# A change to a kernel

A Trainium2 kernel in raw Bass for eight cores. Each change is traced through the code before it is run; then its result is given, and at the end why.

## The reference

~~~python
import math
import jax, jax.numpy as jnp
from jax import lax
import numpy as np
D_MODEL = 2048
BATCH = 4
SEQ = 8192
DEPTH = 1
CHUNK = 64
N_META = 16
Q_BLOCK = 128
N_DIFF_HEADS = 4
DIFF_HEAD_DIM = 128
DIFF_WIDTH = N_DIFF_HEADS * 2 * DIFF_HEAD_DIM
N_FOX_HEADS = 8
FOX_HEAD_DIM = 128
FOX_WIDTH = N_FOX_HEADS * FOX_HEAD_DIM
D_FF = -(-8 * D_MODEL // (3 * 256)) * 256
RMS_EPS = 1e-6
SUBLN_EPS = 1e-5
SPLIT_SIZES = [DIFF_WIDTH, DIFF_WIDTH, DIFF_WIDTH, FOX_WIDTH, FOX_WIDTH, FOX_WIDTH,
               N_FOX_HEADS, D_MODEL, D_MODEL]
SPLIT_OFFSETS = np.cumsum(SPLIT_SIZES)[:-1].tolist()
N_IN_COLS = int(sum(SPLIT_SIZES))
kernel_name = "hybrid_diffattn_fox_gated_block"
def _rms_norm(x, g, eps):
    xf = x.astype(jnp.float32)
    y = xf * lax.rsqrt(jnp.mean(xf * xf, axis=-1, keepdims=True) + eps)
    return (y * g.astype(jnp.float32)).astype(x.dtype)
def _chunk_id(pos):
    return jnp.where(pos < N_META, 0, 1 + (pos - N_META) // CHUNK)
def _alibi_slopes(n):
    return jnp.asarray([2.0 ** (-8.0 * (i + 1) / n) for i in range(n)], dtype=jnp.float32)
def _diff_attention(q, k, v, lam, slopes, pos):
    b, l = q.shape[0], q.shape[1]
    n_blk = l // Q_BLOCK
    key_chunk = _chunk_id(pos)
    q_blk = jnp.moveaxis(q.reshape(b, n_blk, Q_BLOCK, N_DIFF_HEADS, 2, DIFF_HEAD_DIM), 1, 0)
    pos_blk = pos.reshape(n_blk, Q_BLOCK)
    scale = DIFF_HEAD_DIM ** -0.5
    def one_block(args):
        qi, pi = args
        s = jnp.einsum("bqhcd,bkhcd->bhcqk", qi, k).astype(jnp.float32) * scale
        dist = jnp.abs(pi[:, None] - pos[None, :]).astype(jnp.float32)
        s = s - slopes[:, None, None, None] * dist
        visible = key_chunk[None, :] <= _chunk_id(pi)[:, None]
        p = jax.nn.softmax(jnp.where(visible, s, -jnp.inf), axis=-1)
        w = p[:, :, 0] - lam * p[:, :, 1]
        return jnp.einsum("bhqk,bkhe->bqhe", w.astype(v.dtype), v)
    o = lax.map(one_block, (q_blk, pos_blk))
    return jnp.moveaxis(o, 0, 1).reshape(b, l, N_DIFF_HEADS, 2 * DIFF_HEAD_DIM)
def _forgetting_attention(q, k, v, log_f, pos):
    b, l = q.shape[0], q.shape[1]
    n_blk = l // Q_BLOCK
    cum = jnp.moveaxis(jnp.cumsum(log_f, axis=1), 2, 1)
    q_blk = jnp.moveaxis(q.reshape(b, n_blk, Q_BLOCK, N_FOX_HEADS, FOX_HEAD_DIM), 1, 0)
    c_blk = jnp.moveaxis(cum.reshape(b, N_FOX_HEADS, n_blk, Q_BLOCK), 2, 0)
    pos_blk = pos.reshape(n_blk, Q_BLOCK)
    scale = FOX_HEAD_DIM ** -0.5
    def one_block(args):
        qi, ci, pi = args
        s = (jnp.einsum("bqhd,bkhd->bhqk", qi, k).astype(jnp.float32) * scale
             + (ci[:, :, :, None] - cum[:, :, None, :]))
        visible = pos[None, :] <= pi[:, None]
        p = jax.nn.softmax(jnp.where(visible, s, -jnp.inf), axis=-1)
        return jnp.einsum("bhqk,bkhd->bqhd", p.astype(v.dtype), v)
    o = lax.map(one_block, (q_blk, c_blk, pos_blk))
    return jnp.moveaxis(o, 0, 1).reshape(b, l, N_FOX_HEADS * FOX_HEAD_DIM)
def _hybrid_layer(h, pos, slopes, lambda_init, g_mix, w_in, lambda_q1, lambda_k1, lambda_q2,
                  lambda_k2, g_subln, b_f, w_branch_a, w_branch_f, w_out, g_ffn, w_gate,
                  w_up, w_down):
    b, l, _ = h.shape
    u = _rms_norm(h, g_mix, RMS_EPS)
    z = u @ w_in
    qa, ka, va, qf, kf, vf, zf, za_gate, zf_gate = jnp.split(z, SPLIT_OFFSETS, axis=-1)
    lam = (jnp.exp(jnp.sum(lambda_q1.astype(jnp.float32) * lambda_k1.astype(jnp.float32)))
           - jnp.exp(jnp.sum(lambda_q2.astype(jnp.float32) * lambda_k2.astype(jnp.float32)))
           + lambda_init)
    oa = _diff_attention(qa.reshape(b, l, N_DIFF_HEADS, 2, DIFF_HEAD_DIM),
                         ka.reshape(b, l, N_DIFF_HEADS, 2, DIFF_HEAD_DIM),
                         va.reshape(b, l, N_DIFF_HEADS, 2 * DIFF_HEAD_DIM),
                         lam, slopes, pos)
    oa = (_rms_norm(oa, g_subln, SUBLN_EPS) * (1.0 - lambda_init)).reshape(b, l, DIFF_WIDTH)
    log_f = jax.nn.log_sigmoid(zf.astype(jnp.float32) + b_f.astype(jnp.float32))
    of = _forgetting_attention(qf.reshape(b, l, N_FOX_HEADS, FOX_HEAD_DIM),
                               kf.reshape(b, l, N_FOX_HEADS, FOX_HEAD_DIM),
                               vf.reshape(b, l, N_FOX_HEADS, FOX_HEAD_DIM),
                               log_f, pos)
    merged = jax.nn.sigmoid(za_gate) * (oa @ w_branch_a) + jax.nn.sigmoid(zf_gate) * (of @ w_branch_f)
    h = h + merged @ w_out
    v2 = _rms_norm(h, g_ffn, RMS_EPS)
    h = h + (jax.nn.silu(v2 @ w_gate) * (v2 @ w_up)) @ w_down
    return h
def setup_inputs(seed: int = 0) -> dict:
    key = jax.random.key(seed)
    ks = jax.random.split(key, 20)
    f32 = jnp.float32
    def nrm(k, shape, scale):
        return jax.random.normal(k, shape, f32) * scale
    return {
        "x": nrm(ks[0], (BATCH, SEQ, D_MODEL), 1.0),
        "meta": nrm(ks[1], (N_META, D_MODEL), 1.0),
        "g_mix": 1.0 + nrm(ks[2], (DEPTH, D_MODEL), 0.02),
        "w_in": nrm(ks[3], (DEPTH, D_MODEL, N_IN_COLS), D_MODEL ** -0.5),
        "lambda_q1": nrm(ks[4], (DEPTH, DIFF_HEAD_DIM), 0.1),
        "lambda_k1": nrm(ks[5], (DEPTH, DIFF_HEAD_DIM), 0.1),
        "lambda_q2": nrm(ks[6], (DEPTH, DIFF_HEAD_DIM), 0.1),
        "lambda_k2": nrm(ks[7], (DEPTH, DIFF_HEAD_DIM), 0.1),
        "g_subln": 1.0 + nrm(ks[8], (DEPTH, 2 * DIFF_HEAD_DIM), 0.02),
        "b_f": jax.random.uniform(ks[9], (DEPTH, N_FOX_HEADS), f32, 1.0, 4.0),
        "w_branch_a": nrm(ks[10], (DEPTH, DIFF_WIDTH, D_MODEL), DIFF_WIDTH ** -0.5),
        "w_branch_f": nrm(ks[11], (DEPTH, FOX_WIDTH, D_MODEL), FOX_WIDTH ** -0.5),
        "w_out": nrm(ks[12], (DEPTH, D_MODEL, D_MODEL), D_MODEL ** -0.5),
        "g_ffn": 1.0 + nrm(ks[13], (DEPTH, D_MODEL), 0.02),
        "w_gate": nrm(ks[14], (DEPTH, D_MODEL, D_FF), D_MODEL ** -0.5),
        "w_up": nrm(ks[15], (DEPTH, D_MODEL, D_FF), D_MODEL ** -0.5),
        "w_down": nrm(ks[16], (DEPTH, D_FF, D_MODEL), D_FF ** -0.5),
        "g_final": 1.0 + nrm(ks[17], (D_MODEL,), 0.02),
    }
def reference(x, meta, g_mix, w_in, lambda_q1, lambda_k1, lambda_q2, lambda_k2, g_subln, b_f,
              w_branch_a, w_branch_f, w_out, g_ffn, w_gate, w_up, w_down, g_final):
    b, s, _ = x.shape
    l_real = s + N_META
    l_pad = -(-l_real // Q_BLOCK) * Q_BLOCK
    h = jnp.concatenate([jnp.broadcast_to(meta[None].astype(x.dtype), (b, N_META, D_MODEL)), x], axis=1)
    h = jnp.pad(h, ((0, 0), (0, l_pad - l_real), (0, 0)))
    pos = jnp.arange(l_pad, dtype=jnp.int32)
    slopes = _alibi_slopes(N_DIFF_HEADS)
    for i in range(DEPTH):
        lambda_init = 0.8 - 0.6 * math.exp(-0.3 * i)
        h = _hybrid_layer(h, pos, slopes, lambda_init, g_mix[i], w_in[i], lambda_q1[i],
                          lambda_k1[i], lambda_q2[i], lambda_k2[i], g_subln[i], b_f[i],
                          w_branch_a[i], w_branch_f[i], w_out[i], g_ffn[i], w_gate[i],
                          w_up[i], w_down[i])
    h = _rms_norm(h, g_final, RMS_EPS)
    return h[:, N_META:N_META + s]
~~~

## The kernel

This version passes the check below. Parts that the changes do not touch are left out, as marked.

~~~python
import numpy as np
from contextlib import ExitStack
import concourse.bass as bass
import concourse.mybir as mybir
from concourse.bass_utils import run_bass_kernel_spmd
F32 = mybir.dt.float32
BF16 = mybir.dt.bfloat16
AF = mybir.ActivationFunctionType
ALU = mybir.AluOpType
N_DMA_SEMS = 48
N_SW_SEMS = 16
class Sched:
# ... lines 13 to 22 left out
    def add(self, eng, fn, reads=(), writes=(), dma=False):
        oid = len(self.ops)
        reads = list(reads) + ["__all__"]
# ... lines 26 to 55 left out
        op = {"eng": eng, "fn": fn, "deps": keep, "dma": dma, "signal": False,
              "seq": None, "dsem": None, "dval": None}
# ... lines 58 to 82 left out
    def emit(self, stack):
        nc = self.nc
        esem = {e: stack.enter_context(nc.semaphore("es_" + e)) for e in self.ENGS}
        dsem = [stack.enter_context(nc.semaphore("ds_%d" % i)) for i in range(N_DMA_SEMS)]
# ... lines 87 to 94 left out
        def stream(ename, eng):
            waited = {}
            def wait_for(d):
                od = ops[d]
                if od["dma"]:
                    key = ("d", od["dsem"])
                    val = od["dval"]
                    sem = dsem[od["dsem"]]
                else:
                    key = ("e", od["eng"])
                    val = od["seq"]
                    sem = esem[od["eng"]]
                if waited.get(key, 0) >= val:
                    return
                waited[key] = val
                eng.wait_ge(sem, val)
            for op in ops:
# ... lines 112 to 115 left out
                if op["dma"]:
                    prev = op["dval"] - 16
                    key = ("d", op["dsem"])
                    if prev > 0 and waited.get(key, 0) < prev:
                        waited[key] = prev
                        eng.wait_ge(dsem[op["dsem"]], prev)
# ... lines 122 to 131 left out
        def _(eng):
            stream("sp", eng)
        @block.scalar
        def _(eng):
            stream("act", eng)
        @block.vector
        def _(eng):
            stream("dve", eng)
        @block.gpsimd
        def _(eng):
            stream("pool", eng)
        @block.tensor
        def _(eng):
            stream("pe", eng)
class Arena:
# ... lines 147 to 149 left out
        self.off = 0
        self.marks = []
    def alloc(self, shape_free, dtype):
        esz = 4 if dtype == F32 else 2
        n = int(np.prod(shape_free))
        nb = (n * esz + 31) // 32 * 32
        assert self.off + nb <= self.nbytes, ("arena overflow", self.off, nb, self.nbytes)
        a = self.base[:, self.off // 4:(self.off + nb) // 4]
        if dtype != F32:
            a = a.bitcast(dtype)
        a = a[:, 0:n]
        self.off += nb
        if len(shape_free) == 2:
            a = a.rearrange("p (a b) -> p a b", a=shape_free[0])
        elif len(shape_free) == 3:
            a = a.rearrange("p (a b c) -> p a b c", a=shape_free[0], b=shape_free[1])
        return a
    def mark(self):
        self.marks.append(self.off)
    def release(self):
        self.off = self.marks.pop()
D = 2048
KC = 16
SEQ = 8192
NOWN = 4096
NTOK = 8320
DFF = 5632
FC = 44
NEG = -30000.0
SCALE = 128 ** -0.5
# ... lines 180 to 186 stand in the diff
T_ID = T_SEL + 128
T_G = T_ID + 128
T_GSUB = T_G + 48
T_BF = T_GSUB + 256
T_LAM = T_BF + 8
T_END = T_LAM + 512
def build_program(NT=32, dbg=False, upto=3):
    nc = bass.Bass("TRN2", target_bir_lowering=False)
    NOWN_ = NT * 128
    NKT = 2 * NT + 1
    META = 2 * NT
# ... lines 198 to 200 left out
    tabs_d = nc.dram_tensor("tabs", [128, T_END], F32, kind="ExternalInput").ap()
# ... lines 202 to 213 left out
    wsc = nc.dram_tensor("wsc", [58, 128, 8192], BF16, kind="Internal").ap()
    with ExitStack() as st:
        ARENA_W = 53200
        arena_t = st.enter_context(nc.sbuf_tensor("arena", [128, ARENA_W], F32))
        ar = Arena(arena_t[:, :], ARENA_W * 4)
        ps_all = st.enter_context(nc.psum_tensor("ps", [128, 4096], F32))
        ps = [ps_all[:, i * 512:(i + 1) * 512] for i in range(8)]
        S = Sched(nc)
        uid = [0]
        def U(p):
            uid[0] += 1
            return "%s#%d" % (p, uid[0])
        tabs = ar.alloc((T_END,), F32)
# ... lines 227 to 233 left out
        gsub = ar.alloc((256,), F32)
# ... lines 235 to 238 left out
        nlam = ar.alloc((1,), F32)
# ... lines 240 to 265 left out
        def rms_stats(src, n, sq, ksrc, eps=1e-6):
# ... lines 267 to 288 left out
        def load_slab(dst, w_ap, r0, nk, c0, ncol, key):
            src = w_ap[r0:r0 + nk * 128, c0:c0 + ncol].rearrange("(kc p) c -> p kc c", p=128)
# ... lines 291 to 353 left out
        for sbi, (t0, nt, own) in enumerate(sbs):
# ... lines 355 to 371 left out
            for (c0, kind, idx) in slab_list:
# ... lines 373 to 381 left out
                ks = "slab%d" % (si[0] % 2)
# ... lines 383 to 428 left out
        for c0_ in range(0, NKT * 8, 512):
            n_ = min(512, NKT * 8 - c0_)
# ... lines 431 to 449 left out
        convs = []
        pace_t = ar.alloc((8,), F32)
# ... lines 452 to 454 left out
        for sgp in range(4):
            wlist.append((w_o, 0, KC, sgp * 512, 512))
        for sgp in range(11):
            wlist += [(w_g, 0, KC, sgp * 512, 512), (w_u, 0, KC, sgp * 512, 512)]
        for ct in range(16):
            wlist.append((w_d, 0, FC, ct * 128, 128))
        for idx, (w_ap, r0, nk, c0, ncol) in enumerate(wlist):
            wreg[(w_ap.tensor.name, r0, nk, c0, ncol)] = idx
            src = w_ap[r0:r0 + nk * 128, c0:c0 + ncol].rearrange("(kc p) c -> p kc c", p=128)
            dst = wsc[idx][:, 0:nk * ncol].rearrange("p (a b) -> p a b", a=nk)
            convs.append((src, dst))
        KTb = [ar.alloc((NTOK_,), BF16) for _ in range(3)]
# ... lines 467 to 473 stand in the diff
        ewD2 = [ar.alloc((96,), F32) for _ in range(2)]
# ... lines 475 to 490 stand in the diff
        accI = ps_all[:, 3072:4096].rearrange("p (a b) -> p a b", a=4)
        class Head:
            pass
        heads = []
        for hd in range(4):
            for is_diff, h in ((True, hd), (False, 2 * hd), (False, 2 * hd + 1)):
                H = Head()
                H.is_diff, H.h, H.no = is_diff, h, len(heads)
                H.ncol = 256 if is_diff else 128
                H.w = H.ncol + 1
                H.maps = [2 * h, 2 * h + 1] if is_diff else [8 + h]
                H.vcol = h * 256 if is_diff else 1024 + h * 128
                H.local = is_diff and h == 0
                heads.append(H)
        def load_head(H):
            H.KT, H.QT, H.kkq = [], [], []
            for m in H.maps:
                i = cnt_["kq"] % 3
                cnt_["kq"] += 1
                S.add("sp", lambda e, i=i, m=m: e.dma_start(out=KTb[i], in_=kT_s[m]), writes=["KT%d" % i], dma=True)
                S.add("sp", lambda e, i=i, m=m: e.dma_start(out=QTb[i], in_=qT_s[m]), writes=["QT%d" % i], dma=True)
                H.KT.append(KTb[i])
                H.QT.append(QTb[i])
                H.kkq.append(["KT%d" % i, "QT%d" % i])
            vi = H.no % 2
            H.V, H.kv = Vb[vi], "V%d" % vi
            for g0 in range(0, NKT, 13):
                g1 = min(NKT, g0 + 13)
                S.add("sp", lambda e, g0=g0, g1=g1, H=H: e.dma_start(out=H.V[:, g0:g1, 0:H.ncol], in_=v_sv[:, g0:g1, H.vcol:H.vcol + H.ncol]),
                      writes=[H.kv], dma=True)
            S.add("dve", lambda e, H=H: e.memset(H.V[:, :, H.ncol:H.w], 1.0), writes=[H.kv])
        def prep_head(H):
            i = H.no % 2
            h = H.h
            H.kew = "ew%d" % i
            if H.is_diff:
                H.ewD = ewD2[i]
                S.add("act", lambda e: e.activation(out=ewD2[i], in_=tabs[:, T_TABD + h * 96:T_TABD + (h + 1) * 96], func=AF.Exp),
                      reads=["tabs"], writes=[H.kew])
                return
            H.ewO, H.ewI, H.ewR = ewO2[i], ewI2[i], ewR2[i]
            CBh = CB[:, :, h]
            CBr = CBh[:, 0:NT:4]
            S.add("dve", lambda e: e.tensor_tensor(out=ewO2[i], in0=A[:, :, h].unsqueeze(1).broadcast_to([128, NG, NKT]),
                                                   in1=CBr.unsqueeze(2).broadcast_to([128, NG, NKT]), op=ALU.subtract),
                  reads=["A", "CB"], writes=[H.kew])
            for t in range(2):
                S.add("dve", lambda e, t=t: e.tensor_tensor(
                    out=ewI2[i][:, t].rearrange("p (g a) b -> p g a b", a=4),
                    in0=A[:, t * NT:(t + 1) * NT, h].rearrange("p (g a) -> p g a", a=4).unsqueeze(3).broadcast_to([128, NG, 4, 4]),
                    in1=CBh.rearrange("p (g b) -> p g b", b=4).unsqueeze(2).broadcast_to([128, NG, 4, 4]), op=ALU.subtract),
                      reads=["A", "CB"], writes=[H.kew])
            S.add("dve", lambda e: e.tensor_tensor(out=ewR2[i], in0=CBr.unsqueeze(2).broadcast_to([128, NG, 4]),
                                                   in1=CBh.rearrange("p (g b) -> p g b", b=4), op=ALU.subtract),
# ... lines 545 to 552 stand in the diff
            for G in range(NG):
                for c in range(nmap):
                    us = [dict(kind="meta", H=H, G=G, c=c, b0=0, b1=4, kts=[META])]
                    lo = 0
                    if H.is_diff:
                        slope = 2.0 ** (-8.0 * (H.h + 1) / 4)
                        reach = max(dl for dl in range(32) if slope * (255 - 256 * dl) > -120.0)
                        lo = max(0, 4 * G - reach)
                    for i in range(lo, 4 * G):
                        b1 = min(4, i + reach - 4 * G + 1) if H.local else 4
                        us.append(dict(kind="old", H=H, G=G, c=c, b0=0, b1=b1, kts=[i, NT + i], i=i))
                    for a in range(4):
                        i = 4 * G + a
                        b1 = min(4, a + reach + 1) if H.local else 4
                        us.append(dict(kind="in", H=H, G=G, c=c, b0=a, b1=b1, kts=[i, NT + i], i=i))
# ... lines 568 to 594 stand in the diff
            w = H.w
            if u["kind"] == "meta":
                vm = VM[G % 2][0:16, 0:w]
                kvm = "VM%d" % (G % 2)
                ew = (H.ewD[0:16, 64 + 4 * G + 3:64 + 4 * G + 4] if H.is_diff else H.ewO[0:16, G, META:META + 1])
                S.add("dve", lambda e: e.tensor_scalar(out=vm, in0=H.V[0:16, META, 0:w], scalar1=ew, scalar2=None, op0=ALU.mult),
# ... lines 601 to 609 stand in the diff
                n_ = i1 - i
                cur = ((H.no, G, u["c"]), i, i1, r)
                vw_cur["r"] = cur
                dst = VW[r][:, 0:2 * n_ * w].rearrange("p (t a b) -> p t a b", t=2, a=n_)
                srcv = H.V[:, 0:2 * NT, 0:w].rearrange("p (t a) b -> p t a b", t=2)[:, :, i:i1, :]
                if H.is_diff:
                    ew = H.ewD[:, 0:64].rearrange("p (t a) -> p t a", t=2)[:, :, 28 - 4 * G + i:28 - 4 * G + i1]
                else:
                    ew = H.ewO[:, G, 0:2 * NT].rearrange("p (t a) -> p t a", t=2)[:, :, i:i1]
                S.add("dve", lambda e: e.tensor_tensor(out=dst, in0=srcv, in1=ew.unsqueeze(3).broadcast_to([128, 2, n_, w]), op=ALU.mult),
                      reads=[H.kv, H.kew], writes=["VW%d" % r])
            _, i0, i1, r = cur
            v4 = VW[r][:, 0:2 * (i1 - i0) * w].rearrange("p (t a b) -> p t a b", t=2, a=i1 - i0)
            return [v4[:, t, i - i0, :] for t in range(2)], "VW%d" % r
        def emit_st(n, u):
            s = n % 2
            ks = "slot%d" % s
            H, G = u["H"], u["G"]
            if u["kind"] == "T":
                ob = u["ob"]
                nblk = H.ncol // 128
                tb = slot[s][:, 0:512].bitcast(BF16)
                for b in range(4):
                    for blk in range(nblk):
                        o_ = (blk * 4 + b) * 128
                        S.add("pe", lambda e, b=b, blk=blk, o_=o_: e.transpose(tb[:, o_:o_ + 128], obf[ob][:, b, blk * 128:(blk + 1) * 128], ident),
                              reads=["obf%d" % ob, "cst"], writes=[ks])
                return
            c = u["c"]
            q0 = (4 * G + u["b0"]) * 128
            q1 = (4 * G + u["b1"]) * 128
            kp = 16 if u["kind"] == "meta" else 128
            for t, kt in enumerate(u["kts"]):
                S.add("pe", lambda e, t=t, kt=kt: e.matmul(slot[s][0:kp, t * 512 + u["b0"] * 128:t * 512 + u["b1"] * 128],
                                                           lhsT=H.KT[c][:, kt * 128:kt * 128 + kp], rhs=H.QT[c][:, q0:q1], start=True, stop=True),
                      reads=H.kkq[c], writes=[ks])
        def emit_rest(n, u):
            s = n % 2
            ks = "slot%d" % s
            H, G = u["H"], u["G"]
            if u["kind"] == "T":
                ot = cnt_["ot"] % 2
                cnt_["ot"] += 1
                nblk = H.ncol // 128
                tb = slot[s][:, 0:512].bitcast(BF16)[:, 0:nblk * 512].rearrange("p (a b) -> p a b", a=nblk)
                S.add("dve", lambda e: e.tensor_copy(out=oTst[ot][:, 0:nblk, :], in_=tb), reads=[], writes=["oT%d" % ot, ks])
                orow = H.vcol
                for blk in range(nblk):
# ... lines 658 to 779 stand in the diff
        xs = ar.alloc((KC, 512), F32)
        uT3 = ar.alloc((KC, 512), BF16)
        mrg = ar.alloc((KC, 512), BF16)
        aT = ar.alloc((FC, 512), BF16)
        oTc = aT[:, 0:KC, :]
        NXR, NSQ, NG3 = 4, 4, 3
        xr = [ar.alloc((512,), F32) for _ in range(NXR)]
# ... lines 787 to 793 stand in the diff
        sl3 = [ar.alloc((KC * 512,), BF16) for _ in range(NSL)]
        c3 = {"sl": 0, "xr": 0, "sq": 0, "zt": 0}
        def get_slab(w_ap, r0, nk, c0, ncol):
            i = c3["sl"] % NSL
            c3["sl"] += 1
            v = sl3[i][:, 0:nk * ncol].rearrange("p (a b) -> p a b", a=nk)
            idx = wreg[(w_ap.tensor.name, r0, nk, c0, ncol)]
            S.add("sp", lambda e, i=i, idx=idx, n_=nk * ncol: e.dma_start(out=sl3[i][:, 0:n_], in_=wsc[idx][:, 0:n_]),
                  writes=["sl3_%d" % i], dma=True)
# ... lines 803 to 858 left out
        for ch in range(NCH):
# ... lines 860 to 866 left out
            for sgp in range(4):
                for br in range(2):
                    wga, kga = get_slab(w_in, 0, KC, (6152, 8200)[br] + sgp * 512, 512)
                    wa_, kwa = get_slab((w_a, w_f)[br], 0, 8, sgp * 512, 512)
                    for ct in range(4):
# ... lines 872 to 882 left out
                        dst = mrg[:, o_, :] if br == 0 else m2
# ... lines 884 to 956 left out
            def fin_q(q, ch=ch, a0=a0, nxt=nxt):
# ... lines 958 to 963 left out
                out_dmas.append(od)
                if nxt:
                    x_load(ch + 1, q)
            pend_f.append(fin_stats)
            for q in range(4):
                pend_f.append(lambda q=q, f=fin_q: f(q))
        while pend_f:
            pend_f.pop(0)()
# ... lines 972 to 974 left out
        S.emit(st)
    return nc
_CACHE = {}
def _tables(half, NT=32):
    t = np.zeros((128, T_END), np.float32)
    p = np.arange(128, dtype=np.float64)
# ... lines 981 to 987 stand in the diff
            r = dl if h == 0 else 31 - dl
            t[:, T_TABD + h * 96 + r] = s * (p - 256 * dl)
            if half == 0:
                t[:, T_TABD + h * 96 + 32 + r] = NEG if dl == 0 else s * (p - 256 * dl + 128)
            else:
# ... lines 993 to 1002 stand in the diff
    rank[2 * NT] = 0
    for T in range(2 * NT):
        idx = T // 2 + (0 if T % 2 == half else NT)
        rank[idx] = T + 1
    t[0:NKT, T_PREF:T_PREF + NKT] = (rank[:, None] < rank[None, :])
    t[:, T_TRI:T_TRI + 128] = (k <= q)
# ... lines 1009 to 1011 left out
def kernel(x, meta, g_mix, w_in, lambda_q1, lambda_k1, lambda_q2, lambda_k2, g_subln, b_f,
           w_branch_a, w_branch_f, w_out, g_ffn, w_gate, w_up, w_down, g_final):
    x = np.asarray(x, np.float32)
    f = lambda a: np.ascontiguousarray(np.asarray(a, np.float32))
# ... lines 1016 to 1020 left out
    meta = f(meta)
    in_maps = []
    for c in range(8):
        b, half = c // 2, c % 2
# ... lines 1025 to 1037 left out
    for c in range(8):
        b, half = c // 2, c % 2
# ... lines 1040 to 1042 left out
~~~

## The check

Each version is built for the chip and then run in the instruction-level simulator with its race detector on. The run must end, and the outputs must be finite and agree with the reference within bounds. A version can fail by a data race, a semaphore race, a deadlock, NaN or inf, wrong values, a read of memory that it has not written, or a refusal by the build. The simulator fills memory that was never written with NaN and refuses most reads of bytes that still belong to an earlier tile.

## Change 1, to the kernel above

~~~diff
--- before.py
+++ after.py
@@ -180,7 +180,8 @@
 LAMBDA_INIT = 0.2
 T_TABD = 0
 T_MK = T_TABD + 4 * 96
-T_RM = T_MK + 5 * 256
+T_FO = T_MK + 5 * 128
+T_RM = T_FO + 1
 T_PREF = T_RM + 1
 T_TRI = T_PREF + 65
 T_SEL = T_TRI + 128
@@ -467,7 +468,7 @@
         QTb = [ar.alloc((NOWN_,), BF16) for _ in range(3)]
         Vb = [ar.alloc((NKT, 257), BF16) for _ in range(2)]
         NG = NT // 4
-        NPB, NVW, LP = 5, 2, 2
+        NPB, NVW, LP, LPM = 7, 2, 2, 4
         PB = [ar.alloc((2, 512), BF16) for _ in range(NPB)]
         VW = [ar.alloc((8 * 257,), BF16) for _ in range(NVW)]
         VM = [ar.alloc((257,), BF16) for _ in range(2)]
@@ -475,16 +476,16 @@
         ewO2 = [ar.alloc((NG, NKT), F32) for _ in range(2)]
         ewI2 = [ar.alloc((2, NT, 4), F32) for _ in range(2)]
         ewR2 = [ar.alloc((NG, 4), F32) for _ in range(2)]
-        o0 = ar.alloc((4, 256), F32)
-        osum = o0.rearrange("p a b -> p (a b)")[:, 0:4 * 129].rearrange("p (a b) -> p a b", a=4)
-        oold = ar.alloc((4, 129), F32)
+        raw = [ar.alloc((4, 257), F32) for _ in range(2)]
+        osum = raw[0].rearrange("p a b -> p (a b)")[:, 0:4 * 129].rearrange("p (a b) -> p a b", a=4)
+        oold2 = [ar.alloc((4, 129), F32) for _ in range(2)]
         fin = ar.alloc((4, 8), F32)
-        ofp = ar.alloc((4, 256), F32)
-        junk = ar.alloc((256,), BF16)
-        obf = [ar.alloc((4, 256), BF16) for _ in range(2)]
+        obf = [ar.alloc((4, 256), BF16) for _ in range(1)]
+        junk = obf[0][:, 0, :]
+        NOB = 1
         oTst = [ar.alloc((2, 512), BF16) for _ in range(2)]
         v_sv = v_s.rearrange("(kt p) c -> p kt c", p=128)
-        cnt_ = {"kq": 0, "vw": 0, "ob": 0, "ot": 0}
+        cnt_ = {"pb": 0, "kq": 0, "vw": 0, "ob": 0, "ot": 0}
         slot = [ps_all[:, 1024 * i:1024 * (i + 1)] for i in range(2)]
         acc4 = ps_all[:, 2048:4096].rearrange("p (a b) -> p a b", a=4)
         accO = ps_all[:, 2048:3072].rearrange("p (a b) -> p a b", a=4)
@@ -545,8 +546,11 @@
                   reads=["CB"], writes=[H.kew])
             for tl in (ewO2[i], ewI2[i]):
                 S.add("dve", lambda e, tl=tl: e.tensor_scalar(out=tl, in0=tl, scalar1=60.0, scalar2=None, op0=ALU.min), reads=[H.kew], writes=[H.kew])
+            dg = ewI2[i][:, 1].rearrange("p (g a) b -> p g (a b)", a=4)[:, :, 0:16:5]
             for tl in (ewO2[i], ewI2[i], ewR2[i]):
                 S.add("act", lambda e, tl=tl: e.activation(out=tl, in_=tl, func=AF.Exp), reads=[H.kew], writes=[H.kew])
+            S.add("dve", lambda e: e.tensor_scalar(out=dg, in0=dg, scalar1=tabs[:, T_FO:T_FO + 1], scalar2=None, op0=ALU.mult),
+                  reads=["tabs", H.kew], writes=[H.kew])
         units = []
         for H in heads:
             nmap = 2 if H.is_diff else 1
@@ -568,27 +572,73 @@
                     started = set()
                     for u in us:
                         u["grp"] = "I" if (u["kind"] == "in" or H.is_diff) else "O"
-                        u["start"] = {b: (u["grp"], b) not in started for b in range(u["b0"], u["b1"])}
-                        started |= {(u["grp"], b) for b in range(u["b0"], u["b1"])}
-                    seen = set()
-                    for u in reversed(us):
-                        u["stop"] = {b: (u["grp"], b) not in seen for b in range(u["b0"], u["b1"])}
-                        seen |= {(u["grp"], b) for b in range(u["b0"], u["b1"])}
-                    us[-1]["lastG"] = True
-                    us[0]["firstG"] = True
-                    units += us
+                        u["mul"] = H.local or (u["kind"] == "in" and not H.is_diff)
+                    if H.is_diff:
+                        us = us[0:1] + us[-4:] + us[1:-4]
+                        units.append((H, us))
+                    else:
+                        units.append((H, us[:-4]))
+                        units.append((H, us[-4:]))
         order = []
-        wait_t = []
-        for u in units:
-            order.append(u)
-            for w_ in wait_t:
-                w_[0] -= 1
-            while wait_t and wait_t[0][0] <= 0:
-                order.append(wait_t.pop(0)[1])
-            if u.get("lastG") and (not u["H"].is_diff or u["c"] == 1):
-                wait_t.append([LP + 2, dict(kind="T", H=u["H"], G=u["G"])])
-        order += [dict(kind="nop")] * (LP + 2)
-        order += [w_[1] for w_ in wait_t]
+        side = []
+        for H, us in units:
+            if us[0]["kind"] == "in" and not H.is_diff:
+                if us[0]["G"] < NG - 1 or (H.no + 1 < len(heads) and not heads[H.no + 1].is_diff):
+                    side += us
+                else:
+                    order += side + us
+                    side = []
+                continue
+            k_, n_ = 0, len(side)
+            for j, u in enumerate(us):
+                order.append(u)
+                while k_ < n_ and (k_ + 1) * len(us) <= (j + 1) * n_ and len(us) > 1:
+                    order.append(side[k_])
+                    k_ += 1
+            side = side[k_:]
+        def lag(u):
+            return LPM if (u["mul"] or u["kind"] == "in") else LP
+        pv_at = {}
+        due_of = {}
+        for n, u in enumerate(order):
+            key = (u["H"].no, u["G"], u["c"], u["grp"])
+            due = n + lag(u)
+            for k_, d_ in due_of.items():
+                if k_ != key and (u["H"].is_diff or heads[k_[0]].is_diff or k_[3] == u["grp"]):
+                    due = max(due, d_)
+            due_of[key] = max(due, due_of.get(key, 0))
+            pv_at.setdefault(due, []).append(u)
+        pv_seq = [u for k_ in sorted(pv_at) for u in pv_at[k_]]
+        seen = set()
+        for u in pv_seq:
+            key = (u["H"].no, u["G"], u["c"], u["grp"])
+            u["start"] = {b: key + (b,) not in seen for b in range(4)}
+            seen |= {key + (b,) for b in range(u["b0"], u["b1"])}
+        seen, seen2 = set(), set()
+        for u in reversed(pv_seq):
+            key = (u["H"].no, u["G"], u["c"], u["grp"])
+            u["stop"] = {b: key + (b,) not in seen for b in range(4)}
+            seen |= {key + (b,) for b in range(u["b0"], u["b1"])}
+            u["lastP"] = key not in seen2
+            seen2.add(key)
+        seq = []
+        pend_t = []
+        m_ = 0
+        for n, u in enumerate(order):
+            seq.append(u)
+            for v_ in pv_at.get(n, ()):
+                if v_["lastP"] and v_["grp"] == "I" and (not v_["H"].is_diff or v_["c"] == 1):
+                    v_["T"] = dict(kind="T", H=v_["H"], G=v_["G"], mul=False)
+                    pend_t.append([n + 4, v_["T"]])
+            while pend_t and pend_t[0][0] <= n:
+                seq.append(pend_t.pop(0)[1])
+        n_units = len(order)
+        for n in range(n_units, n_units + LPM + 1):
+            for v_ in pv_at.get(n, ()):
+                if v_["lastP"] and v_["grp"] == "I" and (not v_["H"].is_diff or v_["c"] == 1):
+                    v_["T"] = dict(kind="T", H=v_["H"], G=v_["G"], mul=False)
+                    pend_t.append([n + 4, v_["T"]])
+        tail_t = [t_[1] for t_ in pend_t]
         vw_cur = {}
         def scaled_v(u):
             H, G = u["H"], u["G"]
@@ -601,9 +651,9 @@
                       reads=[H.kv, H.kew], writes=[kvm])
                 return [vm], kvm
             i = u["i"]
-            lim = 4 * G + 4 if H.is_diff else 4 * G
+            lim = 4 * G + 4 if i >= 4 * G else 4 * G
             cur = vw_cur.get("r")
-            if cur is None or cur[0] != (H.no, G, u["c"]) or i >= cur[2]:
+            if cur is None or cur[0] != (H.no, G, u["c"]) or i >= cur[2] or i < cur[1]:
                 r = cnt_["vw"] % NVW
                 cnt_["vw"] += 1
                 i1 = min(i + 4, lim)
@@ -658,122 +708,153 @@
                     S.add("sp", lambda e, blk=blk: e.dma_start(out=oT_s[orow + blk * 128:orow + (blk + 1) * 128, G * 512:(G + 1) * 512],
                                                                in_=oTst[ot][:, blk, :]), reads=["oT%d" % ot], writes=[U("scr")], dma=True)
                 return
-            pi = n % NPB
+            pi = u["pi"] = cnt_["pb"] % NPB
+            cnt_["pb"] += 1
             P, kP = PB[pi], "PB%d" % pi
             b0, b1 = u["b0"], u["b1"]
             kp = 16 if u["kind"] == "meta" else 128
             nt = len(u["kts"])
             sv = slot[s].rearrange("p (t q) -> p t q", t=2)
-            if u["kind"] == "in":
-                m0 = T_MK + (H.h if H.is_diff else 4) * 256
-                mk = tabs[:, m0:m0 + 256].rearrange("p (t q) -> p t q", t=2)
-                S.add("dve", lambda e: e.tensor_tensor(out=sv[:, :, b0 * 128:b0 * 128 + 128], in0=sv[:, :, b0 * 128:b0 * 128 + 128], in1=mk, op=ALU.add),
-                      reads=["tabs"], writes=[ks])
             S.add("act", lambda e: e.activation(out=P[0:kp, 0:nt, b0 * 128:b1 * 128], in_=sv[0:kp, 0:nt, b0 * 128:b1 * 128], func=AF.Exp, scale=SCALE),
                   reads=[], writes=[kP, ks])
-            if H.local or (u["kind"] == "in" and not H.is_diff):
+        def emit_post(u):
+            if u["kind"] == "T":
+                return
+            H, G = u["H"], u["G"]
+            P, kP = PB[u["pi"]], "PB%d" % u["pi"]
+            b0, b1 = u["b0"], u["b1"]
+            kp = 16 if u["kind"] == "meta" else 128
+            nt = len(u["kts"])
+            if u["kind"] == "in":
+                m0 = T_MK + (H.h if H.is_diff else 4) * 128
+                Pd = P[:, 0, b0 * 128:b0 * 128 + 128]
+                S.add("dve", lambda e: e.scalar_tensor_tensor(out=Pd, in0=Pd, scalar=3.0e38, in1=tabs[:, m0:m0 + 128], op0=ALU.min, op1=ALU.mult),
+                      reads=["tabs"], writes=[kP])
+                if H.is_diff and not H.local:
+                    Po = P[:, 1, b0 * 128:b0 * 128 + 128]
+                    S.add("dve", lambda e: e.tensor_scalar(out=Po, in0=Po, scalar1=3.0e38, scalar2=tabs[:, T_FO:T_FO + 1], op0=ALU.min, op1=ALU.mult),
+                          reads=["tabs"], writes=[kP])
+            if u["mul"]:
                 nb = b1 - b0
-                for t in range(nt):
-                    if u["kind"] == "meta":
-                        ew = H.ewD[0:kp, 64 + 4 * G:64 + 4 * G + 4]
-                    elif H.is_diff:
-                        dl = 4 * G + b0 - u["i"]
-                        ew = H.ewD[:, 32 * t + dl:32 * t + dl + nb]
-                    else:
-                        ew = H.ewI[:, t, u["i"], b0:b1]
-                    Pv = P[0:kp, t, b0 * 128:b1 * 128].rearrange("p (a q) -> p a q", a=nb)
-                    S.add("dve", lambda e, Pv=Pv, ew=ew: e.tensor_tensor(out=Pv, in0=Pv, in1=ew.unsqueeze(2).broadcast_to([kp, nb, 128]), op=ALU.mult),
-                          reads=[H.kew], writes=[kP])
+                Pv = P[0:kp, 0:nt, b0 * 128:b1 * 128].rearrange("p t (a q) -> p t a q", a=nb)
+                if u["kind"] == "meta":
+                    ew = H.ewD[0:kp, 64 + 4 * G:64 + 4 * G + 4].unsqueeze(1)
+                elif H.is_diff:
+                    dl = 4 * G + b0 - u["i"]
+                    ew = H.ewD[:, 0:64].rearrange("p (t a) -> p t a", t=2)[:, :, dl:dl + nb]
+                else:
+                    ew = H.ewI[:, :, u["i"], b0:b1]
+                S.add("dve", lambda e: e.tensor_tensor(out=Pv, in0=Pv, in1=ew.unsqueeze(3).broadcast_to([kp, nt, nb, 128]), op=ALU.mult),
+                      reads=[H.kew], writes=[kP])
         def bank_of(H, grp, b):
             if H.is_diff:
                 return 4 + b, acc4[:, b, 0:257]
             return (4 if grp == "O" else 6) + b // 2, (accO if grp == "O" else accI)[:, b, 0:129]
-        def emit_pv(n, u):
-            if u["kind"] == "T":
-                return
+        def emit_pv(u):
             H, G = u["H"], u["G"]
-            pi = n % NPB
-            P, kP = PB[pi], "PB%d" % pi
+            P, kP = PB[u["pi"]], "PB%d" % u["pi"]
             kp = 16 if u["kind"] == "meta" else 128
-            if H.local or (u["kind"] == "in" and not H.is_diff):
+            if u["mul"]:
                 vs, kvs = [H.V[0:kp, kt, 0:H.w] for kt in u["kts"]], H.kv
             else:
                 vs, kvs = u["vs"]
+            nt = len(vs)
             for b in range(u["b0"], u["b1"]):
                 bk, acc = bank_of(H, u["grp"], b)
-                for t in range(len(u["kts"])):
+                for t in range(nt):
                     S.add("pe", lambda e, b=b, t=t, acc=acc: e.matmul(acc, lhsT=P[0:kp, t, b * 128:(b + 1) * 128], rhs=vs[t],
                                                                       start=(u["start"][b] and t == 0 and (H.is_diff or b % 2 == 0)),
-                                                                      stop=(u["stop"][b] and t == len(vs) - 1 and (H.is_diff or b % 2 == 1))),
+                                                                      stop=(u["stop"][b] and t == nt - 1 and (H.is_diff or b % 2 == 1))),
                           reads=[kP, kvs], writes=["ps%d" % bk])
-            if H.is_diff and u["kind"] == "in":
-                diff_out(H, G, u["c"], u["i"] - 4 * G)
-            if not H.is_diff and u["kind"] != "in" and (G == 0 or u.get("i") == 4 * G - 1):
-                S.add("dve", lambda e: e.tensor_tensor(out=oold, in0=accO[:, :, 0:129], in1=H.ewR[:, G, :].unsqueeze(2).broadcast_to([128, 4, 129]),
-                                                       op=ALU.mult), reads=["ps4", "ps5", H.kew], writes=["oold"])
-            if not H.is_diff and u.get("lastG"):
-                ob = cnt_["ob"] % 2
-                cnt_["ob"] += 1
-                u["T"]["ob"] = ob
-                S.add("dve", lambda e: e.tensor_tensor(out=osum, in0=accI[:, :, 0:129], in1=oold, op=ALU.add),
-                      reads=["ps6", "ps7", "oold"], writes=["o0"])
-                S.add("dve", lambda e: e.reciprocal(out=fin[:, :, 0:1], in_=osum[:, :, 128:129]), reads=["o0"], writes=["fin"])
-                S.add("dve", lambda e: e.tensor_tensor(out=obf[ob][:, :, 0:128], in0=osum[:, :, 0:128], in1=fin[:, :, 0:1].broadcast_to([128, 4, 128]),
-                                                       op=ALU.mult), reads=["o0", "fin"], writes=["obf%d" % ob])
-            if H.is_diff and u.get("lastG") and u["c"] == 1:
-                ob = cnt_["ob"] % 2
-                cnt_["ob"] += 1
-                u["T"]["ob"] = ob
+            if H.is_diff:
+                for b in range(4):
+                    if u["stop"][b] and u["b0"] <= b < u["b1"]:
+                        S.add("dve", lambda e, b=b: e.tensor_copy(out=raw[u["c"]][:, b, :], in_=acc4[:, b, 0:257]),
+                              reads=["ps%d" % (4 + b)], writes=["raw%d" % u["c"]])
+            if not u["lastP"]:
+                return
+            if H.is_diff:
+                c = u["c"]
+                R = raw[c]
+                S.add("dve", lambda e: e.reciprocal(out=fin[:, :, c:c + 1], in_=R[:, :, 256:257]), reads=["raw%d" % c], writes=["fin"])
+                if c == 0:
+                    S.add("dve", lambda e: e.tensor_tensor(out=R[:, :, 0:256], in0=R[:, :, 0:256], in1=fin[:, :, 0:1].broadcast_to([128, 4, 256]), op=ALU.mult),
+                          reads=["fin"], writes=["raw0"])
+                    return
+                u["T"]["ob"] = 0
+                S.add("dve", lambda e: e.tensor_tensor(out=fin[:, :, 2:3], in0=fin[:, :, 1:2], in1=nlam.unsqueeze(1).broadcast_to([128, 4, 1]), op=ALU.mult),
+                      reads=["fin", "nlam"], writes=["fin"])
+                for b in range(4):
+                    S.add("dve", lambda e, b=b: e.scalar_tensor_tensor(out=R[:, b, 0:256], in0=R[:, b, 0:256], scalar=fin[:, b, 2:3], in1=raw[0][:, b, 0:256],
+                                                                       op0=ALU.mult, op1=ALU.add), reads=["fin", "raw0"], writes=["raw1"])
+                    S.add("act", lambda e, b=b: e.activation(out=junk, in_=R[:, b, 0:256], func=AF.Square, accum_out=fin[:, b, 3:4]),
+                          reads=["raw1"], writes=["obf0", "fin"])
                 S.add("act", lambda e: e.activation(out=fin[:, :, 4:5], in_=fin[:, :, 3:4], func=AF.Ln, bias=eps_t[:, 1:2], scale=1.0 / 256),
                       reads=["fin", "eps"], writes=["fin"])
                 S.add("act", lambda e: e.activation(out=fin[:, :, 5:6], in_=fin[:, :, 4:5], func=AF.Exp, scale=-0.5), reads=["fin"], writes=["fin"])
                 for b in range(4):
-                    S.add("dve", lambda e, b=b: e.scalar_tensor_tensor(out=obf[ob][:, b, :], in0=ofp[:, b, :], scalar=fin[:, b, 5:6], in1=gsub,
-                                                                       op0=ALU.mult, op1=ALU.mult), reads=["ofp", "fin", "cst3"], writes=["obf%d" % ob])
-        def diff_out(H, G, c, b):
-            ka = "ps%d" % (4 + b)
-            S.add("dve", lambda e: e.reciprocal(out=fin[:, b, 0:1], in_=acc4[:, b, 256:257]), reads=[ka], writes=["fin"])
-            if c == 0:
-                S.add("dve", lambda e: e.tensor_scalar(out=o0[:, b, :], in0=acc4[:, b, 0:256], scalar1=fin[:, b, 0:1], scalar2=None, op0=ALU.mult),
-                      reads=[ka, "fin"], writes=["o0"])
-                return
-            S.add("dve", lambda e: e.tensor_tensor(out=fin[:, b, 2:3], in0=fin[:, b, 0:1], in1=nlam, op=ALU.mult), reads=["fin", "nlam"], writes=["fin"])
-            S.add("dve", lambda e: e.scalar_tensor_tensor(out=ofp[:, b, :], in0=acc4[:, b, 0:256], scalar=fin[:, b, 2:3], in1=o0[:, b, :],
-                                                          op0=ALU.mult, op1=ALU.add), reads=[ka, "fin", "o0"], writes=["ofp"])
-            S.add("act", lambda e: e.activation(out=junk, in_=ofp[:, b, :], func=AF.Square, accum_out=fin[:, b, 3:4]),
-                  reads=["ofp"], writes=["junk", "fin"])
+                    S.add("dve", lambda e, b=b: e.scalar_tensor_tensor(out=obf[0][:, b, :], in0=R[:, b, 0:256], scalar=fin[:, b, 5:6], in1=gsub,
+                                                                       op0=ALU.mult, op1=ALU.mult), reads=["raw1", "fin", "cst3"], writes=["obf0"])
+            elif u["grp"] == "O":
+                oold = oold2[G % 2]
+                for hb in range(2):
+                    S.add("dve", lambda e, hb=hb: e.tensor_tensor(
+                        out=oold[:, 2 * hb:2 * hb + 2, :], in0=accO[:, 2 * hb:2 * hb + 2, 0:129],
+                        in1=H.ewR[:, G, 2 * hb:2 * hb + 2].unsqueeze(2).broadcast_to([128, 2, 129]), op=ALU.mult),
+                          reads=["ps%d" % (4 + hb), H.kew], writes=["oold%d" % (G % 2)])
+            else:
+                oold = oold2[G % 2]
+                u["T"]["ob"] = 0
+                S.add("dve", lambda e: e.tensor_tensor(out=osum, in0=accI[:, :, 0:129], in1=oold, op=ALU.add),
+                      reads=["ps6", "ps7", "oold%d" % (G % 2)], writes=["raw0"])
+                S.add("dve", lambda e: e.reciprocal(out=fin[:, :, 0:1], in_=osum[:, :, 128:129]), reads=["raw0"], writes=["fin"])
+                S.add("dve", lambda e: e.tensor_tensor(out=obf[0][:, :, 0:128], in0=osum[:, :, 0:128], in1=fin[:, :, 0:1].broadcast_to([128, 4, 128]),
+                                                       op=ALU.mult), reads=["raw0", "fin"], writes=["obf0"])
         if upto >= 2:
-            tq = {}
-            for u in order:
-                if u["kind"] == "T":
-                    tq[(u["H"].no, u["G"])] = u
-            for u in units:
-                if u.get("lastG") and (not u["H"].is_diff or u["c"] == 1):
-                    u["T"] = tq[(u["H"].no, u["G"])]
             load_head(heads[0])
             prep_head(heads[0])
-            seq = order
             step_c = (len(seq) - 120) // len(convs)
-            next_c = [12]
-            for n in range(len(seq) + LP):
-                if n < len(seq):
-                    u = seq[n]
-                if n < len(seq) and u["kind"] != "nop":
-                    H = u["H"]
-                    if u.get("lastG") and u["G"] == 0 and u["c"] == 0 and H.no + 1 < len(heads):
-                        load_head(heads[H.no + 1])
-                        prep_head(heads[H.no + 1])
-                    if u["kind"] != "T" and not (H.local or (u["kind"] == "in" and not H.is_diff)):
-                        u["vs"] = scaled_v(u)
-                    emit_st(n, u)
-                    emit_rest(n, u)
-                    if convs and u["kind"] != "T" and n >= next_c[0]:
-                        next_c[0] += step_c
-                        src, dst = convs.pop(0)
-                        S.add("pool", lambda e: e.memset(pace_t, 0.0), reads=["PB%d" % (n % NPB)], writes=["pace"])
-                        S.add("pool", lambda e, src=src, dst=dst: e.dma_start(out=dst, in_=src), writes=[U("wsc")], dma=True)
-                if n - LP >= 0 and seq[n - LP]["kind"] != "nop":
-                    emit_pv(n - LP, seq[n - LP])
+            next_c = 12
+            n = -1
+            slot_n = 0
+            for q_ in seq + ["tail"]:
+                if q_ == "tail":
+                    for m_ in range(n + 1, n + 1 + LPM):
+                        if m_ == n + 1:
+                            emit_post(prev)
+                        for v_ in pv_at.get(m_, ()):
+                            emit_pv(v_)
+                    for t_ in tail_t:
+                        emit_st(slot_n, t_)
+                        emit_rest(slot_n, t_)
+                        slot_n += 1
+                    break
+                u = q_
+                H = u["H"]
+                if u["kind"] == "T":
+                    emit_st(slot_n, u)
+                    emit_rest(slot_n, u)
+                    slot_n += 1
+                    continue
+                n += 1
+                if u["kind"] == "meta" and u["G"] == 2 and u["c"] == 0 and H.no + 1 < len(heads):
+                    load_head(heads[H.no + 1])
+                    prep_head(heads[H.no + 1])
+                if not u["mul"]:
+                    u["vs"] = scaled_v(u)
+                emit_st(slot_n, u)
+                emit_rest(slot_n, u)
+                slot_n += 1
+                if n >= next_c and convs:
+                    next_c += step_c
+                    src, dst = convs.pop(0)
+                    S.add("pool", lambda e: e.memset(pace_t, 0.0), reads=["PB%d" % u["pi"]], writes=["pace"])
+                    S.add("pool", lambda e, src=src, dst=dst: e.dma_start(out=dst, in_=src), writes=[U("wsc")], dma=True)
+                if n > 0:
+                    emit_post(prev)
+                prev = u
+                for v_ in pv_at.get(n, ()):
+                    emit_pv(v_)
         ar.release()
         S.fence(dummy)
         ar.mark()
@@ -787,7 +868,7 @@
         sqr = [ar.alloc((512,), BF16) for _ in range(NSQ)]
         rsB = [tabs[:, 0:512], tabs[:, 512:1024]]
         rsF = SPL.rearrange("p a b -> p (a b)")[:, 0:512]
-        rst = tabs[:, 1024:1536]
+        rst = ar.alloc((512,), F32)
         zt = [tabs[:, T_LAM:T_LAM + 512]] + [ar.alloc((512,), F32) for _ in range(NG3 - 1)]
         m2 = ar.alloc((512,), BF16)
         NSL = 4
@@ -981,7 +1062,6 @@
     slopes = [2.0 ** (-8.0 * (i + 1) / 4) for i in range(4)]
     k = p[:, None]
     q = p[None, :]
-    off = 0.0 if half == 1 else NEG
     for h in range(4):
         s = slopes[h]
         for dl in range(32):
@@ -993,10 +1073,9 @@
                 t[:, T_TABD + h * 96 + 32 + r] = s * (p - 256 * dl - 128)
             t[:, T_TABD + h * 96 + 64 + dl] = s * (p - 16 - 128 * (2 * dl + half))
         vis = (k // 64) <= (q // 64)
-        t[:, T_MK + h * 256:T_MK + h * 256 + 128] = np.where(vis, np.minimum(2 * s * (q - k), 0.0), NEG) / SCALE
-        t[:, T_MK + h * 256 + 128:T_MK + (h + 1) * 256] = off / SCALE
-    t[:, T_MK + 4 * 256:T_MK + 4 * 256 + 128] = np.where(k <= q, 0.0, NEG) / SCALE
-    t[:, T_MK + 4 * 256 + 128:T_MK + 5 * 256] = off / SCALE
+        t[:, T_MK + h * 128:T_MK + h * 128 + 128] = np.where(vis, np.exp(np.minimum(2 * s * (q - k), 0.0)), 0.0)
+    t[:, T_MK + 4 * 128:T_MK + 5 * 128] = (k <= q)
+    t[:, T_FO] = 1.0 if half == 1 else 0.0
     t[:, T_RM] = (p < 16)
     NKT = 2 * NT + 1
     rank = np.zeros(NKT)
~~~

### Trace

1. Diff hunks in order.
 - Constants: `T_MK` takes 5*128 columns, new `T_FO`; later offsets move.
 - Buffers: `NPB` 7, `LPM` 4; `raw`, `oold2`; `ofp` gone; `obf` is one buffer and `junk` aliases it.
 - `prep_head`: `dg` scaled by `T_FO`.
 - Schedule: `side`, `pv_at`, `seq`, `tail_t`.
 - `scaled_v`: new `lim` and `i < cur[1]`.
 - Masks move from PSUM adds to multiplies in `emit_post`; `emit_pv` absorbs the finals (banks 4 to 7).
 - Driver loop rewritten; `rst` gets its own memory; `_tables` writes masks as factors and `T_FO`.

2. Tables. `T_MK`=384, `T_FO`=1024, `T_RM`=1025, `T_LAM`=1787, `T_END`=2299. `rsB` covers columns 0 to 1023 (decay and masks). The old `rst` at 1024:1536 would now cover `T_FO` through `T_ID`, and it has moved. Closed.

3. Space. Phase 2: PB +4096, raw +4160, oold +2080, ofp -4096, junk -512, obf -2048, tabs -2560, net +1120 bytes. Listed allocations with tabs come to 200192 of 212800 bytes; the hidden persistent tiles are unseen, so the total cannot be formed. Phase 3 changes by 2048-2560, so it shrinks.

4. Masks. Fox: `0:16:5` selects elements 0, 5, 10, 15, the a=b entries, so the other tile's diagonal gets weight 0 when half is 0. Diff h>0: `Po` is scaled by `T_FO`. Diff h=0: column 32+0 of the table is NEG for half 0, hence exp gives 0. The `scalar_tensor_tensor` has two SBUF inputs starting at partition 0, legal on VectorE. The four-dimensional multiply has p, t, a, q, the shape that the V scaling already uses. Values are bounded by the min, so no 0*inf arises there.

5. Are accumulation flags right after reordering? Diff order is meta, in a=0..3, old. Meta at n is due n+2 (n+3 at most, after a G=0 group), in0 at n+1 is due n+5, so meta starts all four banks. `start` and `stop` come from `pv_seq`, the emission order. Fox starts at even b only: the first `in` unit covers 0..3, clearing bank 6 at b=0 and bank 7 at b=2. The Trainium skill's PSUM page says the flagged matmul clears bits of the whole bank and a later unflagged one overwrites where the bit is clear, so b=1 and b=3 begin correctly. Flags hold.

6. Rotations. A unit's due is never above n+4, and PB returns at n+7. VW: an `in` batch at n..n+3 is due by n+7; old batches come in fours (reach 8, 30, 31 give `lo` a multiple of 4), so the slot returns at n+8 or n+9. For G=0 the other slot is used between. VM alternates by G, and equal G recurs five units later. No overwrite.

7. Next-head loads happen at `meta` with G=2. Following a fox head, the carried `side` has 4 units of the earlier head plus 4 of G=0, placed in O(1), which has 5 units: O, s0, O, s1, s2, O, s3, O, s4, s5, O, s6, s7. The earlier head's s3 sits at 6, due 10; O(1) ends at 10, due 12; O(2) meta is at 13. `oold2[1]` is therefore read at 10 before it is rewritten at 12, and V and KT are free by 13.

8. `obf` now has one buffer: can a final overwrite it before its transpose unit is emitted? A final in `pv_at[n]` does `pend_t.append([n + 4, v_["T"]])`, and the loop does `seq.append(u)` first, then the pops with `pend_t[0][0] <= n`. So T stands after unit n+4. In the driver, unit n+4 also runs `for v_ in pv_at.get(n, ()): emit_pv(v_)` before the next entry of `seq` is taken. Finals must therefore be at least five units apart.

9. Distances. Diff c=1 finals are at least ten apart. In step 7's case the finals are due 10 and 16, with the first T after unit 14: safe. A middle fox group: I(1) is spread over O(2), nine units, ending far from I(0). These close.

10. The remaining path is the last G of a fox head whose next head is diff, as head no 2 before no 3. O(7) has `us[:-4]`, 1+28=29 units. The test `(k_ + 1) * len(us) <= (j + 1) * n_` with k=3, n_=4 is 116 <= 4(j+1), met only at j=28. So the last unit of I(6) lands right after O(7)'s last unit; call its index e. Then `order += side + us` puts I(7) at e+1..e+4.

11. With `lag` 4, I(6)'s last PV is due e+4 and I(7)'s last is due e+8. The max over `due_of` raises neither: I(6)'s e+4 is below I(7)'s first due e+5. At e+4, T(6) is queued for e+8. At n=e+8 `seq` gets the unit, then T(6). The driver at unit e+8 runs I(7)'s last `emit_pv`, which writes `obf[0]` under `obf0`, and only then emits T(6), whose transposes read `obf[0]`.

12. Does a tracked dependency save it? The names are consistent: T(6) reads `obf0` after the second write, so the order is enforced in the wrong direction. There is no race to report; T(6) transposes G=7's data and stores it to columns G=6 of `oT_s`. T(7) later stores the same data to G=7.

13. The last head, no 11, has the same spacing. Units end at e+4; T(6), queued for e+8, falls in `tail_t`, emitted after the tail has run every `emit_pv`. It too reads I(7)'s result. Heads no 2, 5, 8 and 11 (fox heads 1, 3, 5, 7) are affected, 512 own tokens on every core.

14. Size. Half of the fox columns for one eighth of the tokens hold another block's attention. With gates near 3 (b_f 1 to 4) the forget weights favour nearby keys, so the two blocks differ substantially, and the difference passes through `w_branch_f` and `w_out` into the output.

15. Weighing: flags, masks and other rotations close; the arena total is unseen, with growth small. The `obf` overwrite is certain on every schedule and leaves finite data. The forecast is wrong values in block G=6.

Verdict before the run: it gives wrong values (chance of passing: 6 in 100).

### Result

The version gave wrong values.

~~~text
output 0 (4, 8192, 2048): relative error 6.949e-02 (under 2e-2 is asked for); farthest at (0, 6144, 966): 0.5606943964958191 for 1.871117115020752
~~~

## Why change 1 failed

Another version passed the same check. Against the failing version (the hunks that bear on the fault; one other is left out):

~~~diff
--- before.py
+++ after.py
@@ -478,12 +478,12 @@
         ewR2 = [ar.alloc((NG, 4), F32) for _ in range(2)]
         raw = [ar.alloc((4, 257), F32) for _ in range(2)]
         osum = raw[0].rearrange("p a b -> p (a b)")[:, 0:4 * 129].rearrange("p (a b) -> p a b", a=4)
-        oold2 = [ar.alloc((4, 129), F32) for _ in range(2)]
+        oold3 = [ar.alloc((4, 129), F32) for _ in range(3)]
         fin = ar.alloc((4, 8), F32)
         obf = [ar.alloc((4, 256), BF16) for _ in range(1)]
         junk = obf[0][:, 0, :]
         NOB = 1
-        oTst = [ar.alloc((2, 512), BF16) for _ in range(2)]
+        oTst = [ar.alloc((2, 512), BF16)]
         v_sv = v_s.rearrange("(kt p) c -> p kt c", p=128)
         cnt_ = {"pb": 0, "kq": 0, "vw": 0, "ob": 0, "ot": 0}
         slot = [ps_all[:, 1024 * i:1024 * (i + 1)] for i in range(2)]
@@ -624,18 +624,20 @@
         seq = []
         pend_t = []
         m_ = 0
+        def last_in(v_):
+            return v_["lastP"] and v_["grp"] == "I" and (not v_["H"].is_diff or v_["c"] == 1)
         for n, u in enumerate(order):
+            while pend_t and (pend_t[0][0] <= n - 1 or any(last_in(v_) for v_ in pv_at.get(n, ()))):
+                seq.append(pend_t.pop(0)[1])
             seq.append(u)
             for v_ in pv_at.get(n, ()):
-                if v_["lastP"] and v_["grp"] == "I" and (not v_["H"].is_diff or v_["c"] == 1):
+                if last_in(v_):
                     v_["T"] = dict(kind="T", H=v_["H"], G=v_["G"], mul=False)
                     pend_t.append([n + 4, v_["T"]])
-            while pend_t and pend_t[0][0] <= n:
-                seq.append(pend_t.pop(0)[1])
         n_units = len(order)
-        for n in range(n_units, n_units + LPM + 1):
+        for n in range(n_units, max(pv_at) + 1):
             for v_ in pv_at.get(n, ()):
-                if v_["lastP"] and v_["grp"] == "I" and (not v_["H"].is_diff or v_["c"] == 1):
+                if last_in(v_):
                     v_["T"] = dict(kind="T", H=v_["H"], G=v_["G"], mul=False)
                     pend_t.append([n + 4, v_["T"]])
         tail_t = [t_[1] for t_ in pend_t]
@@ -796,17 +797,19 @@
                     S.add("dve", lambda e, b=b: e.scalar_tensor_tensor(out=obf[0][:, b, :], in0=R[:, b, 0:256], scalar=fin[:, b, 5:6], in1=gsub,
                                                                        op0=ALU.mult, op1=ALU.mult), reads=["raw1", "fin", "cst3"], writes=["obf0"])
             elif u["grp"] == "O":
-                oold = oold2[G % 2]
+                o3 = (H.no * NG + G) % 3
+                oold = oold3[o3]
                 for hb in range(2):
                     S.add("dve", lambda e, hb=hb: e.tensor_tensor(
                         out=oold[:, 2 * hb:2 * hb + 2, :], in0=accO[:, 2 * hb:2 * hb + 2, 0:129],
                         in1=H.ewR[:, G, 2 * hb:2 * hb + 2].unsqueeze(2).broadcast_to([128, 2, 129]), op=ALU.mult),
-                          reads=["ps%d" % (4 + hb), H.kew], writes=["oold%d" % (G % 2)])
+                          reads=["ps%d" % (4 + hb), H.kew], writes=["oold%d" % o3])
             else:
-                oold = oold2[G % 2]
+                o3 = (H.no * NG + G) % 3
+                oold = oold3[o3]
                 u["T"]["ob"] = 0
                 S.add("dve", lambda e: e.tensor_tensor(out=osum, in0=accI[:, :, 0:129], in1=oold, op=ALU.add),
-                      reads=["ps6", "ps7", "oold%d" % (G % 2)], writes=["raw0"])
+                      reads=["ps6", "ps7", "oold%d" % o3], writes=["raw0"])
                 S.add("dve", lambda e: e.reciprocal(out=fin[:, :, 0:1], in_=osum[:, :, 128:129]), reads=["raw0"], writes=["fin"])
                 S.add("dve", lambda e: e.tensor_tensor(out=obf[0][:, :, 0:128], in0=osum[:, :, 0:128], in1=fin[:, :, 0:1].broadcast_to([128, 4, 128]),
                                                        op=ALU.mult), reads=["raw0", "fin"], writes=["obf0"])
@@ -819,12 +822,12 @@
             slot_n = 0
             for q_ in seq + ["tail"]:
                 if q_ == "tail":
-                    for m_ in range(n + 1, n + 1 + LPM):
-                        if m_ == n + 1:
-                            emit_post(prev)
-                        for v_ in pv_at.get(m_, ()):
-                            emit_pv(v_)
+                    emit_post(prev)
                     for t_ in tail_t:
+                        if t_ is tail_t[-1]:
+                            for m_ in range(n + 1, max(pv_at) + 1):
+                                for v_ in pv_at.get(m_, ()):
+                                    emit_pv(v_)
                         emit_st(slot_n, t_)
                         emit_rest(slot_n, t_)
                         slot_n += 1
~~~

Two overwrites, both in G=6; the message does not separate them. Token 6144 is tile 48, own tile 24 of half 0, which is G=6.

First, fox heads followed by a diff head (no 2, 5, 8) and the last head (no 11). I(6)'s last unit is e and I(7)'s is e+4, so their finals are e+4 and e+8. `pend_t.append([n + 4, v_["T"]])` with `seq.append(u)` ahead of the pops emits T(6) after unit e+8, whose `emit_pv` has refilled `obf[0]`. For head 11 the tail does the same.

Second, fox heads followed by a fox head (no 1, 4, 7, 10). The next head's O(0) is unit e+1, due e+3, and writes `oold2[0]`; I(6)'s final reads `oold2[0]` at e+4. `due_of` does not hold it back, since the groups differ.

The names are the same, so `Sched` orders the wrong sequence and no race shows. The `while pend_t` ahead of `seq.append(u)`, with `any(last_in(v_)...)`, and the tail's `t_ is tail_t[-1]` cure the first. `oold3` with `(H.no * NG + G) % 3` cures the second: for head 1, G=6 takes 2, G=7 takes 0 and the next O(0) takes 1. The code decides the rule: a buffer may be refilled only after its reader is emitted. A chip would compute the same wrong values (not run).

The trace in hindsight. The forecast was right. Steps 8, 10 and 11 decided it, and the failing token lies in the block they name; step 13's tail case also holds.

Step 7 tested only `oold2[1]` at a fox-to-fox change. It left out `oold2[0]`: O(0) writes it at e+3, before I(6) reads it at e+4.

Step 14, "Half of the fox columns": all eight fox heads are damaged in G=6, four by `obf`, four by `oold2`.

Step 15, "other rotations close": `oold2` does not. The passing version has neither fault.

Step 2, "`T_FO` through `T_ID`": `T_G` is 1475 and `T_GSUB` 1523, so 1024:1536 also covers `T_G` and 13 columns of `T_GSUB`.

Step 4, "bounded by the min": the `min` guards `Pd` and, for diff h>0, `Po`. The other tile's diagonal block of the fox heads and of diff h=0 meets its weight 0 with no `min`; the outputs were finite all the same.

Step 5, "n+3 at most": diff head 0 is `H.local`, so its `meta` has `u["mul"]` and `lag` 4 and is due n+4. That is still before in0 at n+5, so the conclusion stands.

Step 3 left the arena total open; the run reached outputs, which settles it.

To carry over. When a change delays consumers in a software pipeline and shrinks or keeps a rotating buffer, list the write and read positions of each buffer at every kind of head boundary, for every index of the rotation; tracked names keep emission order, even a wrong one.
